# A change to a kernel

A Trainium2 kernel in raw Bass. Each change is traced through the code before it is run; then its result is given, and at the end why.

## The inputs

From the reference program:

~~~python
D_MODEL = 1024
BATCH = 1
SEQ = 1024
DEPTH = 1
DEC_BATCH = 8
DEC_SEQ = 1
PAST_LEN = 1024
PAGE_SIZE = 128
H_A = 4
DK_A = 32
DV_A = 64
GATE_RANK = 16
GATE_TAU = 16.0
GLA_CHUNK = 64
H_D = 12
DH_D = 64
DIL_CONFIGS = ((128, 1), (512, 4), (2048, 16))
MAX_WINDOW = 2048
N_BUCKETS = 32
MAX_DISTANCE = 2048
N_EXPERTS = 16
N_EXPERT_GROUPS = 4
TOP_K = 2
D_FF_EXPERT = 512
EPS = 1e-6
MIX_WIDTH = H_A * DV_A + H_D * DH_D
PROJ_SIZES = (H_A * DK_A, H_A * DK_A, H_A * DV_A, GATE_RANK, H_A * DV_A, H_D * DH_D, H_D * DH_D, H_D * DH_D)
D_IN = sum(PROJ_SIZES)
kernel_name = "hymba_gla_dilated_moe_step"
_drawn_inputs = setup_inputs
def setup_inputs(seed: int = 0) -> dict:
    key = jax.random.key(seed)
    ks = jax.random.split(key, 32)
    f32 = jnp.float32
    win = min(MAX_WINDOW, PAST_LEN)
    def nrm(k, shape, s):
        return jax.random.normal(k, shape, f32) * s
    return {
        "x_prompt": nrm(ks[0], (BATCH, SEQ, D_MODEL), 1.0),
        "x_sample": nrm(ks[1], (DEC_BATCH, DEC_SEQ, D_MODEL), 1.0),
        "state_gla": nrm(ks[2], (DEPTH, DEC_BATCH, H_A, DK_A, DV_A), 1.0),
        "cache_win_k": nrm(ks[3], (DEPTH, DEC_BATCH, win, H_D, DH_D), 1.0),
        "cache_win_v": nrm(ks[4], (DEPTH, DEC_BATCH, win, H_D, DH_D), 1.0),
        "c_prompt": nrm(ks[5], (BATCH, D_MODEL), 1.0),
        "c_sample": nrm(ks[6], (DEC_BATCH, D_MODEL), 1.0),
        "w_ada": nrm(ks[7], (DEPTH, D_MODEL, 6 * D_MODEL), 0.3 * D_MODEL ** -0.5),
        "b_ada": nrm(ks[8], (DEPTH, 6 * D_MODEL), 0.02),
        "norm1_g": 1.0 + nrm(ks[9], (DEPTH, D_MODEL), 0.02),
        "norm2_g": 1.0 + nrm(ks[10], (DEPTH, D_MODEL), 0.02),
        "w_in": nrm(ks[11], (DEPTH, D_MODEL, D_IN), D_MODEL ** -0.5),
        "w_gate_up": nrm(ks[12], (DEPTH, GATE_RANK, H_A * DK_A), GATE_RANK ** -0.5),
        "b_gate": nrm(ks[13], (DEPTH, H_A * DK_A), 0.1),
        "gla_norm_g": 1.0 + nrm(ks[14], (DEPTH, H_A * DV_A), 0.02),
        "w_o": nrm(ks[15], (DEPTH, MIX_WIDTH, D_MODEL), MIX_WIDTH ** -0.5),
        "rel_bias": nrm(ks[16], (N_BUCKETS, H_D), 0.5),
        "router_w": nrm(ks[17], (D_MODEL, N_EXPERTS), D_MODEL ** -0.5),
        "router_b": nrm(ks[18], (N_EXPERTS,), 0.01),
        "moe_w_gate": nrm(ks[19], (DEPTH, N_EXPERTS, D_MODEL, D_FF_EXPERT), D_MODEL ** -0.5),
        "moe_w_up": nrm(ks[20], (DEPTH, N_EXPERTS, D_MODEL, D_FF_EXPERT), D_MODEL ** -0.5),
        "moe_w_down": nrm(ks[21], (DEPTH, N_EXPERTS, D_FF_EXPERT, D_MODEL), D_FF_EXPERT ** -0.5),
        "final_norm_g": 1.0 + nrm(ks[22], (D_MODEL,), 0.02),
    }
def setup_inputs(seed=0):
    import zlib
    import numpy as np
    out = dict(_drawn_inputs(seed))
    spreads = {}
    factors = {'cache_win_k': 3.79,
     'cache_win_v': 3.056,
     'gla_norm_g': 38.232,
     'rel_bias': 3.68,
     'final_norm_g': 7.814,
     'norm2_g': 4.261}
    for name, (base, spread) in spreads.items():
        noise = np.random.default_rng([zlib.crc32(name.encode()), seed]).standard_normal(out[name].shape)
        drawn = base * np.exp(spread * noise) if base else spread * noise
        out[name] = __import__('jax').numpy.asarray(drawn.astype(out[name].dtype))
    for name, factor in factors.items():
        out[name] = (out[name] * factor).astype(out[name].dtype)
    return out
~~~

## The kernel

This version passes the check below. Parts that the changes do not touch are left out, as marked.

~~~python
import concourse.bass as bass
from concourse import mybir
from contextlib import ExitStack
F32 = mybir.dt.float32
F16 = mybir.dt.float16
I32 = mybir.dt.int32
U32 = mybir.dt.uint32
ALU = mybir.AluOpType
ACT = mybir.ActivationFunctionType
AX_X = mybir.AxisListType.X
P = 128
D = 1024
KC = D // P
S = 1024
NB = 8
PT = S // P
NT = PT + 1
TOK = S + NB
HA, DK, DV = 4, 32, 64
# ... lines 20 to 23 left out
QW = HD * DH
NE, NG, PG = 16, 4, 4
# ... lines 26 to 31 stand in the diff
GN = S + P - 1
CK = 256
NEG = -1e30
WS = 1024.0
# ... lines 36 to 46 left out
A_SMALL = (CONST_COLS + 31) // 32 * 32
A_MOD = A_SMALL + 1184
# ... lines 49 to 56 left out
A_STAGE = ARENA - 3 * PIECE
class Steps:
    def __init__(self, eng, sem):
        self.eng, self.sem, self.n, self.at, self.turn, self.per = eng, sem, 0, 0, None, 0
    def value(self):
        return self.n if self.turn is None else self.turn * self.per + self.n
    def done(self, ins, wait=True):
        ins.then_inc(self.sem, 1)
        self.n += 1
        if wait:
            self.eng.wait_ge(self.sem, self.value())
    def enter(self, turn, per):
        self.turn, self.per, self.at = turn, per, self.n
    def leave(self, turns):
        assert self.n - self.at == self.per, (self.n - self.at, self.per)
        self.turn = None
        self.n = self.at + turns * self.per
def build(nc, x_prompt, x_sample, state_gla, cache_win_k, cache_win_v, c_prompt, c_sample, w_ada, b_ada, norm1_g,
# ... lines 75 to 79 left out
    yp = y_prompt.rearrange("a s d -> (a s) d")
    ys = y_sample.rearrange("a s d -> (a s) d")
# ... lines 82 to 96 left out
    slot_rows = nc.dram_tensor("slot_rows", [SLOTS, D], F32, kind="Internal").ap()
    with ExitStack() as ctx:
        def sem(name):
            return ctx.enter_context(nc.semaphore(name))
        arena = ctx.enter_context(nc.sbuf_tensor("arena", [P, ARENA], F32))
        banks = ctx.enter_context(nc.psum_tensor("banks", [P, 8 * 512], F32))
        ids = ctx.enter_context(nc.sbuf_tensor("ids", [P, 2 * NT + NT + 2], U32))
        etab = ctx.enter_context(nc.sbuf_tensor("etab", [1, NE + 1], I32))
        gidx = ctx.enter_context(nc.sbuf_tensor("gidx", [P, 1], U32))
        def V(off, cols, rows=P):
            return arena[0:rows, off:off + cols]
        def C(name, rows=P):
            o, w = _cols[name]
            return V(A_CONST + o, w, rows)
        def bank(b, cols=512, rows=P, n=1):
            return banks[0:rows, 512 * b:512 * b + cols]
# ... lines 113 to 136 left out
        ss, rs = V(o_ss, NT * HA), V(o_rs, NT * HA)
        den, mx, nmx = V(o_den, 2 * PT), V(o_mx, 2), V(o_nmx, 2)
        rden = V(o_rden, 2 * PT)
        w12 = V(o_w12, 2 * NT)
        mod = V(A_MOD, 6 * D, 33)
        SH1, SC1, G1, SH2, SC2, G2 = range(6)
# ... lines 143 to 145 left out
        def modrow(i, rows=33):
            return mod[0:rows, i * D:(i + 1) * D]
        def rows_of(t):
            return P if t < PT else NB
# ... lines 150 to 219 left out
        xr = [V(a1 + s * D, D) for s in range(2)]; a1 += 2 * D
# ... lines 221 to 223 left out
        bcG1, bcA2, bcS2 = (V(a1 + i * D, D) for i in range(3)); a1 += 3 * D
# ... lines 225 to 232 left out
        sco, sel, msel, tA, tB, one1, one2, both = (R(RE) for _ in range(8))
# ... lines 234 to 241 left out
        X1 = V(A_X1, NT * D).rearrange("p (t n) -> p t n", t=NT)
        g2b = V(A_G2, D)
        m0 = A_MOE
        w_hi, w_lo = [], []
        for s in range(2):
# ... lines 247 to 252 stand in the diff
        assert m0 + 3 * FF <= A_STAGE
        stage = [V(A_STAGE + r * PIECE, PIECE) for r in range(3)]
        xg = V(A_MOD, D)
        xgTh = V(A_MOD + D, D // 2).bitcast(F16).rearrange("p (k n) -> p k n", k=KC)
# ... lines 257 to 272 stand in the diff
        cum_ps = sem("cum_ps"); edec_ok = sem("edec_ok"); scaled_ok = sem("scaled_ok"); gT_ps = sem("gT_ps")
        k2T_ok = sem("k2T_ok"); q4T_ok = sem("q4T_ok"); blk_ok = sem("blk_ok"); att_ps = sem("att_ps")
# ... lines 275 to 286 left out
        ohb_ok = sem("ohb_ok"); qb_ps = sem("qb_ps"); slog_ok = sem("slog_ok"); sprod = sem("sprod")
        selfd_ok = sem("selfd_ok"); slT_ps = sem("slT_ps"); smax_ok = sem("smax_ok"); sexp_ok = sem("sexp_ok")
# ... lines 289 to 307 stand in the diff
        @block.sync
        def _(sp):
# ... lines 310 to 314 left out
            def load_ada(j, s):
                sp.dma_start(wa[s], w_ada_v[:, :, bass.ds(j * 512, 512)]).then_inc(ada_in[s], 16)
                sp.dma_start(ba[s], b_ada[0:1, bass.ds(j * 512, 512)].partition_broadcast(33)).then_inc(ada_in[s], 16)
            for s in range(3):
                load_ada(s, s)
            sp.dma_start(nrm[:, 0:D], norm1_g[0:1, :].partition_broadcast(33)).then_inc(vec_in, 16)
            sp.dma_start(nrm[:, D:2 * D], norm2_g[0:1, :].partition_broadcast(33)).then_inc(vec_in, 16)
            sp.dma_start(gng, gla_norm_g[0:1, :].partition_broadcast(P)).then_inc(vec_in, 16)
            sp.dma_start(V(o_wgu, P, RANK), w_gate_up[0]).then_inc(vec_in, 16)
            sp.dma_start(arena[RANK:RANK + 1, o_wgu:o_wgu + P], b_gate[0:1, :]).then_inc(vec_in, 16)
            rb_v = router_b.rearrange("(a n) -> a n", a=1)
            sp.dma_start(V(o_rb, NE), rb_v.partition_broadcast(P)).then_inc(vec_in, 16)
            with sp.Fori(0, 3) as i:
                for s in range(3):
                    sp.wait_ge(ada_added, i * 3 + (s + 1))
                    sp.nop(nofuse=True)
                    load_ada(i * 3 + (s + 3), s)
            for t in range(NT):
                if t >= 2:
                    sp.wait_ge(hT_ps, t - 1)
                sp.dma_start(xt[t % 2][0:rows_of(t)], xp[t * P:(t + 1) * P] if t < PT else xs).then_inc(x_in[t % 2], 16)
# ... lines 336 to 350 left out
            def load_w(c):
                for g in range(3):
                    sp.dma_start(wP[:, :, g], w_pair[:, :, g, bass.ds(c * P, P)]).then_inc(wP_in, 16)
# ... lines 354 to 357 left out
            def pair_dmas(c, last, more):
                sp.wait_ge(qkv_ok, c * NT + NT)
                sp.nop(nofuse=True)
                sp.dma_start(kp_v[:, :, bass.ds(c * P, P)], qkv[:, 0:PT, 128:256]).then_inc(kv_out, 16)
                sp.dma_start(vp_v[:, :, bass.ds(c * P, P)], qkv[:, 0:PT, 256:384]).then_inc(kv_out, 16)
# ... lines 363 to 380 left out
            for h in range(2):
                sp.dma_start(slot_rows[NE * P:, 512 * h:512 * h + 512].rearrange("(t p) n -> p t n", p=P),
                             zeros.unsqueeze(1).broadcast_to([P, MT - NE, 512])).then_inc(rows_zero, 16)
# ... lines 384 to 388 left out
            sp.wait_ge(rows_zero, 32)
# ... lines 390 to 393 left out
            def load_cache(dst, src, b, s_in):
                sp.dma_start(dst[:, 0], src[b, 896:1024]).then_inc(s_in, 16)
                sp.dma_start(dst[0:96, 1], src[b, 512:896].rearrange("(n r) d -> n r d", r=4)[:, 0]).then_inc(s_in, 16)
                sp.dma_start(dst[96:128, 1], src[b, 0:512].rearrange("(n r) d -> n r d", r=16)[:, 0]).then_inc(s_in, 16)
# ... lines 398 to 405 left out
            def load_piece(e, p):
                if p < 4:
                    src = (wg_flat, wu_flat)[p // 2][bass.ds(e * D + (p % 2) * (D // 2), D // 2), :]
                else:
                    src = wd_flat[bass.ds(e * FF + (p % 2) * (FF // 2), FF // 2), :]
                n = FF if p < 4 else D
                sp.dma_start(stage[p % 3].rearrange("p (k n) -> p k n", n=n), src.rearrange("(k p) n -> p k n", p=P))\
                  .then_inc(piece_in[p % 3], 16)
            sp.dma_start(wO, w_o_v).then_inc(wO_in, 16)
# ... lines 415 to 454 stand in the diff
            stage_end(pool, 0)
# ... lines 456 to 461 left out
            def keep_values(c):
                pool.wait_ge(oT_ps, c + 1)
                pool.wait_ge(qkv_ok, c * NT + NT)
                pool.nop(nofuse=True)
                nc.gpsimd.tensor_copy(vcur, qkv[:, 0:PT, 256:384]).then_inc(v_ok, 1)
            with pool.Fori(0, PAIRS - 1) as c:
                keep_values(c)
# ... lines 469 to 480 stand in the diff
                n = rows_of(t)
                for j in range(2):
# ... lines 483 to 493 stand in the diff
                pool.wait_ge(gi_in, t * 16 + 16)
# ... lines 495 to 509 stand in the diff
            A = nc.scalar.activation
            eps = C("eps")
            act.wait_ge(const_in, 16)
            act.wait_ge(crow_in, 48)
            A(csig, crow, ACT.Exp, scale=-1.0).then_inc(neg_exp_c, 1)
            act.wait_ge(csT_ps, 1)
            A(csT.rearrange("p k m -> p (k m)"), bank(7, KC * 33), ACT.Copy).then_inc(csT_ok, 1)
            for t in range(NT):
# ... lines 518 to 524 stand in the diff
                    A(hTh[:, :, (t - 1) * P:t * P], banks[:, 512 * b:512 * b + 1024].rearrange("p (k n) -> p k n", k=KC),
                      ACT.Copy).then_inc(hT_hi, 1)
            act.wait_ge(hT_ps, NT)
            A(hTh[:, :, S:TOK], bank(2 * (PT % 2), KC * NB).rearrange("p (k n) -> p k n", k=KC), ACT.Copy).then_inc(hT_hi, 1)
            stage_end(act, 0)
            act.wait_ge(wG_in, 32)
            A(wGh, wG, ACT.Copy, scale=WS).then_inc(whi_ok, 1)
            for t in range(NT):
                n = rows_of(t)
                act.wait_ge(gproj_ps, t + 1)
                A(proj[0:n, t, 0:512], bank(4 + 2 * (t % 2), 512, n), ACT.Copy, scale=1.0 / WS).then_inc(gprojA, 1)
# ... lines 536 to 542 left out
            A(sT1, sT1, ACT.Ln, bias=C("one", NB)).then_inc(lnz_ok, 1)
            act.wait_ge(cum_ps, 1)
            ed = Steps(act, edec_ok)
            ed.done(A(E[0], banks[:, 0:D], ACT.Exp), wait=False)
            ed.done(A(E[1], banks[:, 0:D], ACT.Exp, scale=-1.0), wait=False)
            ed.done(A(E[2], banks[:, 1024:1024 + D], ACT.Exp), wait=False)
            ed.done(A(E[3], banks[:, 2048:2048 + D], ACT.Exp), wait=False)
            ed.done(A(eblast, bank(6, PT), ACT.Exp), wait=False)
            ed.done(A(sA, sL, ACT.Exp), wait=False)
            act.wait_ge(gT_ps, 1)
            A(k2T, banks[:, 0:D], ACT.Copy).then_inc(k2T_ok, 1)
            for t in range(PT):
# ... lines 555 to 557 left out
                A(attS[t % 2], bank(t % 2), ACT.Copy).then_inc(att_cp, 1)
                act.wait_ge(og_ps, t + 1)
                A(oG[:, t], bank(2 + t % 2, 256), ACT.Copy).then_inc(og_cp, 1)
            act.wait_ge(so_ps, 1)
            act.wait_ge(cleared, 5)
            A(oG[0:NB, PT], bank(0, 256, NB), ACT.Copy).then_inc(og_cp, 1)
# ... lines 564 to 567 left out
            A(rs, ss, ACT.Sqrt, scale=1.0 / DV, bias=eps).then_inc(ostd_ok, 1)
            A(tG, proj[:, :, 528:784], ACT.Exp, scale=-1.0).then_inc(rexp_ok, 1)
            act.wait_ge(ogT_ps, 1)
            for c in range(2):
                lk.done(A(mixT[:, c, 0:S], banks[:, 1024 * c:1024 * c + D], ACT.Copy), wait=False)
                lk.done(A(mixT[:, c, S:TOK], bank(4 + c, NB), ACT.Copy), wait=False)
# ... lines 574 to 579 left out
            def store_qkv(c, t, b):
                n = rows_of(t)
                act.wait_ge(qkv_ps, c * NT + (t + 1))
                A(qkv[0:n, t], bank(b, 384, n), ACT.Copy, scale=1.0 / WS).then_inc(qkv_ok, 1)
            def store_kT(c):
                act.wait_ge(qkT_ps, c + 1)
                A(kT, banks[:, 1024:2048], ACT.Copy).then_inc(kT_ok, 1)
            def attend(c, last):
                act.wait_ge(qkv_ok, c * NT + NT)
                qs_ = qkv[0:NB, PT].rearrange("p (g n) -> p g n", g=3)
                A(sqk[:, :, bass.ds(c * P, P)], qs_[:, 0:2], ACT.Copy).then_inc(sq_ok, 1)
                A(sqv[:, bass.ds(c * P, P)], qs_[:, 2], ACT.Copy).then_inc(sq_ok, 1)
                def exp_tile(a):
# ... lines 593 to 596 left out
                    A(pB[a % 2][:, 0:n], sB[a % 2][:, 0:n], ACT.Exp, bias=nmx[:, a % 2:a % 2 + 1],
                      accum_out=den[:, a:a + 1]).then_inc(p_ok, 1)
                exp_tile(0)
                for a in range(16):
# ... lines 601 to 606 left out
                    A(pTB[a % 2][:, 0:n], bank(4, n), ACT.Copy).then_inc(pt0_ok, 1)
# ... lines 608 to 620 left out
                A(mixT[:, bass.ds(c + 2, 1), 0:512].rearrange("p a (t n) -> p (a t) n", t=4),
                  bank(4).rearrange("p (t n) -> p t n", t=4)[:, :, ::-1], ACT.Copy).then_inc(pair_act, 1)
# ... lines 623 to 632 left out
            A(srow, srow, ACT.Exp, bias=V(o_stat + 1, 1, NB * HD), accum_out=V(o_stat + 2, 1, NB * HD)).then_inc(sexp_ok, 1)
            act.wait_ge(spT_ps, 1)
            lk.done(A(spT.rearrange("p c n -> p (c n)"), bank(6, 192), ACT.Copy), wait=False)
            A(pselfT, bank(7, NB * HD, NB), ACT.Copy).then_inc(spT_ok, 1)
# ... lines 637 to 645 stand in the diff
                w = n
                A(h2T[:, :, 0:w], banks[:, 2048:2048 + KC * w].rearrange("p (k n) -> p k n", k=KC), ACT.Copy).then_inc(h2T_ok, 1)
            act.wait_ge(lr_ps, NT)
# ... lines 649 to 667 stand in the diff
                A(hidTh.rearrange("p k n -> p (k n)"), bank(4), ACT.Copy).then_inc(hidT_hi, 1)
                high_rows(t + 1)
                split(2)
                split(3)
                act.wait_ge(y_ps, t + 1)
                act.wait_ge(yrow_out, t * 16 + 16)
                A(yM[:, 0:512], bank(5), ACT.Copy, scale=1.0 / WS).then_inc(yA_cp, 1)
                act.wait_ge(yA_cp, t + 2)
                act.wait_ge(yB_cp, t + 2)
                act.dma_start(slot_rows[bass.ds(t * P, P), :], yM).then_inc(yrow_out, 16)
                split(4)
                split(5)
            def expert(e, s, last):
                start = act.value_load(etab[0:1, bass.ds(e, 1)], min_val=0, max_val=MT - 1)
                end = act.value_load(etab[0:1, bass.ds(e + 1, 1)], min_val=1, max_val=MT)
                tile(start, (lambda p: None) if last else (lambda p: split_piece(e + 1, 1 - s, p)))
# ... lines 684 to 691 stand in the diff
                expert(i * 2 + 1, 1, False)
            expert(NE - 2, 0, False)
            expert(NE - 1, 1, True)
# ... lines 695 to 705 stand in the diff
            lk = Steps(dve, dve_link)
            cl = Steps(dve, cleared)
# ... lines 708 to 723 left out
            with dve.Fori(0, 4) as i:
                ad.enter(i, 3)
                for s in range(3):
                    dve.wait_ge(ada_ps, i * 3 + (s + 1))
                    ad.done(v.tensor_tensor(mod[:, bass.ds(i * 1536 + s * 512, 512)], bank(4 + s, 512, 33), ba[s], ALU.add), wait=False)
                ad.leave(4)
            dve.wait_ge(ada_added, 12)
            dve.wait_ge(vec_in, 96)
            mo = Steps(dve, mod_ok)
            mo.done(v.scalar_tensor_tensor(out=modrow(SC1), in0=modrow(SC1), scalar=1.0, in1=nrm[:, 0:D], op0=ALU.add, op1=ALU.mult))
            mo.done(v.scalar_tensor_tensor(out=modrow(SC2), in0=modrow(SC2), scalar=1.0, in1=nrm[:, D:2 * D], op0=ALU.add, op1=ALU.mult))
            def low_hT(t):
                n, b = rows_of(t), 2 * (t % 2)
                dve.wait_ge(hT_hi, t + 1)
                v.tensor_tensor(hTl[:, :, t * P:t * P + n], banks[:, 512 * b:512 * b + KC * n].rearrange("p (k n) -> p k n", k=KC),
                                hTh[:, :, t * P:t * P + n], ALU.subtract).then_inc(hT_ok, 1)
# ... lines 740 to 752 stand in the diff
            stage_end(dve, 0)
# ... lines 754 to 758 left out
            v.scalar_tensor_tensor(out=wGl, in0=wG, scalar=WS, in1=wGh, op0=ALU.mult, op1=ALU.subtract).then_inc(wlo_ok, 1)
            for t in range(NT):
                n = rows_of(t)
                dve.wait_ge(gproj_ps, t + 1)
                v.tensor_scalar(proj[0:n, t, 512:GW], bank(5 + 2 * (t % 2), GW - 512, n), 1.0 / WS, None, ALU.mult).then_inc(gprojB, 1)
# ... lines 764 to 907 left out
            v.tensor_tensor(selfd.rearrange("p (b h) -> p b h", b=NB), selfl.unsqueeze(1).broadcast_to([NB, NB, HD]),
                            C("diag8", NB).rearrange("p (b h) -> p b h", b=NB), ALU.mult).then_inc(selfd_ok, 1)
            for b in range(NB):
# ... lines 911 to 918 left out
                v.tensor_reduce(lg[:, :, HD * b:HD * b + HD], prod.rearrange("p (c h d) -> p c h d", c=2, h=HD), AX_X,
                                ALU.add).then_inc(slog_ok, 1)
            dve.wait_ge(slT_ps, 1)
            n = NB * HD
            lk.done(v.scalar_tensor_tensor(out=srow[:, 0:CK], in0=bank(4, CK, n), scalar=DH ** -0.5, in1=sbias[:, 0:CK],
                                           op0=ALU.mult, op1=ALU.add), wait=False)
# ... lines 925 to 932 left out
            v.tensor_tensor(pself, srow[:, CK:CK + 1].broadcast_to([n, NB]), C("seq8", n), ALU.mult).then_inc(sp_ok, 1)
# ... lines 934 to 938 left out
            for t in range(NT):
# ... lines 940 to 960 stand in the diff
            bcE = lambda a, k: a.unsqueeze(2).broadcast_to([P, a.shape[1], k])
            dve.wait_ge(rexp2, 2)
            lk.done(v.tensor_scalar(sco, sco, 1.0, None, ALU.add))
            lk.done(v.reciprocal(sco, sco))
            lk.done(v.tensor_tensor(v3(sel), v3(sco), V(o_rb, NE).unsqueeze(1).broadcast_to([P, NT, NE]), ALU.add))
            p6 = pair6.rearrange("p (g j) -> p g j", j=6)
            s4 = v4(sel)
            lk.done(v.tensor_tensor(p6[:, :, 0:3], s4[:, :, 0:3], s4[:, :, 1:4], ALU.add), wait=False)
            lk.done(v.tensor_tensor(p6[:, :, 3:5], s4[:, :, 0:2], s4[:, :, 2:4], ALU.add), wait=False)
# ... lines 970 to 1014 left out
            lk.done(v.tensor_tensor(cE, tE.unsqueeze(1).broadcast_to([P, NE, NE]), C("before").rearrange("p (e f) -> p e f", e=NE), ALU.mult))
# ... lines 1016 to 1020 left out
            for j, one in enumerate((one1, one2)):
                lk.done(v.tensor_tensor(tA, rank, one, ALU.mult))
                lk.done(v.tensor_reduce(sl[:, :, j:j + 1], v3(tA), AX_X, ALU.add))
            lk.done(v.tensor_copy(ids[:, 0:2 * NT], slotf))
            lk.done(v.tensor_copy(ids[:, 2 * NT:3 * NT], C("tokid")))
# ... lines 1026 to 1068 stand in the diff
                tile(start, (lambda p: None) if last else (lambda p: split_piece(e + 1, 1 - s, p)))
# ... lines 1070 to 1077 stand in the diff
                expert(i * 2 + 1, 1, False)
            expert(NE - 2, 0, False)
            expert(NE - 1, 1, True)
# ... lines 1081 to 1098 stand in the diff
            pe.wait_ge(const_in, 16)
            pe.wait_ge(crow_in, 48)
            pe.wait_ge(cleared, 2)
            pe.wait_ge(bias_ps, 1)
            oh, ohs = C("oh", 33), C("ohs", 33)
# ... lines 1104 to 1112 left out
            with pe.Fori(0, 4) as i:
# ... lines 1114 to 1116 left out
                        last = mm(bank(4 + s, 512, 33), csT[:, k], wa[s][:, k], start=(k == 0), stop=(k == KC - 1))
                    last.then_inc(ada_ps, 1)
# ... lines 1119 to 1125 stand in the diff
                for k in range(KC):
                    last = tr(banks[:, 512 * b + n * k:512 * b + n * k + n], xt[t % 2][0:n, k * P:(k + 1) * P], ident[0:n, 0:n])
                last.then_inc(hT_ps, 1)
            stage_end(pe, 0)
            def products(out, t, wh, wl, ks, first, last):
                n = rows_of(t)
# ... lines 1132 to 1155 left out
            pe.wait_ge(vec_in, 96)
# ... lines 1157 to 1310 left out
            mm(bank(5, 1, n), selfd, C("ones", NB)[:, 0:1], start=True, stop=True).then_inc(slT_ps, 1)
# ... lines 1312 to 1328 left out
            pe.wait_ge(wO_in, 32)
# ... lines 1330 to 1336 stand in the diff
                        last = mm(bank(b + h, 512, n), mixT[:, k, t * P:t * P + n], wO[:, k, 512 * h:512 * h + 512], start=(k == 0), stop=(k == KC - 1))
# ... lines 1338 to 1344 stand in the diff
                    last = tr(banks[:, 2048 + n * k:2048 + n * k + n], h2[t % 2][0:n, k * P:(k + 1) * P], ident[0:n, 0:n])
# ... lines 1346 to 1358 left out
            mm(bank(1, RE), C("ones"), both, start=True, stop=True).then_inc(rank_ps, 1)
# ... lines 1360 to 1374 left out
            def tile(t, s, e):
# ... lines 1376 to 1382 stand in the diff
                pe.wait_ge(hid_ok, t + 1)
                for k in range(4):
                    last = tr(bank(4)[:, k * P:(k + 1) * P], hid[:, k * P:(k + 1) * P], ident)
# ... lines 1386 to 1392 stand in the diff
                    last = pairs(bank(5 + h), hidTh, hidTl, lambda k: w_hi[s][2][:, k * D + h * 512:k * D + h * 512 + 512],
                                 lambda k: w_lo[s][2][:, k * D + h * 512:k * D + h * 512 + 512], range(4))
                last.then_inc(y_ps, 1)
            def expert(e, s):
                start = pe.value_load(etab[0:1, bass.ds(e, 1)], min_val=0, max_val=MT - 1)
                end = pe.value_load(etab[0:1, bass.ds(e + 1, 1)], min_val=1, max_val=MT)
                tile(start, s, e)
                with pe.If(end - start - 1):
                    with pe.Fori(start + 1, end) as t:
                        tile(t, s, None)
# ... lines 1403 to 1444 left out
    put("before", np.tile((np.arange(NE)[None, :] < np.arange(NE)[:, None]).reshape(1, -1), (P, 1)))
# ... lines 1446 to 1474 left out
~~~

## The check

Each version is built for the chip and then run in the instruction-level simulator with its race detector on. The run must end, and the outputs must be finite and agree with the reference within bounds. A version can fail by a data race, a semaphore race, a deadlock, NaN or inf, wrong values, a read of memory that it has not written, or a refusal by the build. The simulator fills memory that was never written with NaN and refuses most reads of bytes that still belong to an earlier tile.

## Change 1, to the kernel above

~~~diff
--- before.py
+++ after.py
@@ -26,6 +26,9 @@
 FF = 512
 MT = 2 * TOK // P + NE
 SLOTS = MT * P
+YS = 4
+DVE_PIECES = (0, 2, 3, 5)
+POOL_PIECES = (1, 4)
 PIECE = 2048
 EPS = 1e-6
 X_LOADS = ((NT + 1) // 2, NT // 2)
@@ -247,6 +250,7 @@
             for parts in (w_hi, w_lo):
                 parts.append([V(m0 + i * PIECE, PIECE).bitcast(F16) for i in range(3)])
                 m0 += 3 * PIECE
+        gmin = V(A_MOD + 4 * D, FF)
         sg, hid = V(m0, FF), V(m0 + FF, FF)
         hidTh = V(m0 + 2 * FF, FF // 2).bitcast(F16).rearrange("p (k n) -> p k n", k=4)
         hidTl = V(m0 + 2 * FF + FF // 2, FF // 2).bitcast(F16).rearrange("p (k n) -> p k n", k=4)
@@ -257,16 +261,17 @@
         xgTl = V(A_MOD + D + D // 2, D // 2).bitcast(F16).rearrange("p (k n) -> p k n", k=KC)
         yM = V(A_MOD + 2 * D, D)
         c0 = A_MOE
-        yA = [V(c0 + s * D, D) for s in range(2)]
-        yB = [V(c0 + (2 + s) * D, D) for s in range(2)]
-        fng = V(c0 + 4 * D, D)
-        sqj3 = V(c0 + 5 * D, D)
+        yA = [V(c0 + s * D, D) for s in range(YS)]
+        yB = [V(c0 + (YS + s) * D, D) for s in range(YS)]
+        sqj3 = V(c0 + 2 * YS * D, D)
+        fng = V(A_MOD + 3 * D, D)
         const_in = sem("const_in"); crow_in = sem("crow_in"); vec_in = sem("vec_in")
         cleared = sem("cleared"); neg_exp_c = sem("neg_exp_c"); silu_c = sem("silu_c"); csT_ps = sem("csT_ps")
         csT_ok = sem("csT_ok"); ada_in = [sem(f"ada_in{s}") for s in range(3)]; ada_ps = sem("ada_ps")
-        ada_added = sem("ada_added"); mod_ok = sem("mod_ok"); bc1_ok = sem("bc1_ok"); bc2_ok = sem("bc2_ok")
+        ada_added = sem("ada_added"); mod_ok = sem("mod_ok"); bc_ok = sem("bc_ok")
         bias_ps = sem("bias_ps"); bias_ok = sem("bias_ok")
-        x_in = [sem(f"x_in{s}") for s in range(2)]; x_ssq = sem("x_ssq"); h_ok = sem("h_ok"); hT_ps = sem("hT_ps")
+        x_in = [sem(f"x_in{s}") for s in range(2)]; rms_ok = sem("rms_ok"); norm_ok = sem("norm_ok");
+        hT_ps = sem("hT_ps")
         hT_ok = sem("hT_ok"); act_link = sem("act_link"); dve_link = sem("dve_link"); pool_link = sem("pool_link")
         wG_in = sem("wG_in"); gproj_ps = sem("gproj_ps"); gprojA = sem("gprojA"); gprojB = sem("gprojB")
         gl_ps = sem("gl_ps"); gl_ok = sem("gl_ok"); z_ps = sem("z_ps"); lnz_ok = sem("lnz_ok"); loga_ok = sem("loga_ok")
@@ -289,19 +294,24 @@
         sp_ok = sem("sp_ok"); spT_ps = sem("spT_ps"); spT_ok = sem("spT_ok"); sov_ps = sem("sov_ps")
         smix_ok = sem("smix_ok")
         wO_in = sem("wO_in")
-        op_ps = sem("op_ps"); x1_ok = sem("x1_ok"); x1_std = sem("x1_std"); h2_ok = sem("h2_ok")
+        op_ps = sem("op_ps"); res_ok = sem("res_ok")
         h2_out = [sem(f"h2_out{s}") for s in range(2)]; h2T_ps = sem("h2T_ps"); h2T_ok = sem("h2T_ok"); lr_ps = sem("lr_ps")
         rexp2 = sem("rexp2"); both_ok = sem("both_ok"); rank_ps = sem("rank_ps"); route_ok = sem("route_ok")
         zero_ok = sem("zero_ok"); st_zero = sem("st_zero"); st_out = sem("st_out")
         gi_in = sem("gi_in"); xg_in = sem("xg_in"); piece_in = [sem(f"piece_in{r}") for r in range(3)]
-        phi_ok = sem("phi_ok"); plo_ok = sem("plo_ok")
+        phi_ok = sem("phi_ok"); plo_dve = sem("plo_dve"); plo_pool = sem("plo_pool")
+        gabs_ok = sem("gabs_ok"); gln_ok = sem("gln_ok"); gsub_ok = sem("gsub_ok"); ya_sc = sem("ya_sc")
         xgT_ps = sem("xgT_ps"); xgT_hi = sem("xgT_hi"); xgT_ok = sem("xgT_ok"); g_ps = sem("g_ps"); u_ps = sem("u_ps")
         gexp_ok = sem("gexp_ok"); hid_ok = sem("hid_ok"); hidT_ps = sem("hidT_ps"); hidT_hi = sem("hidT_hi")
         hidT_ok = sem("hidT_ok"); y_ps = sem("y_ps"); yA_cp = sem("yA_cp"); yB_cp = sem("yB_cp"); yrow_out = sem("yrow_out")
-        ya_in = [sem(f"ya_in{s}") for s in range(2)]; mix_link = sem("mix_link"); rows_zero = sem("rows_zero"); x2_ok = sem("x2_ok"); x2_std = sem("x2_std")
-        y_ok = sem("y_ok"); y_out = [sem(f"y_out{s}") for s in range(2)]
+        ya_in = [sem(f"ya_in{s}") for s in range(YS)]; mix_link = sem("mix_link"); rows_zero = sem("rows_zero")
+        y_out = [sem(f"y_out{s}") for s in range(YS)]
         stage_done = sem("stage_done")
         block = ctx.enter_context(nc.Block())
+        def low_made(eng, e, p):
+            for done, mine in ((plo_dve, DVE_PIECES), (plo_pool, POOL_PIECES)):
+                if p in mine:
+                    eng.wait_ge(done, e * len(mine) + (mine.index(p) + 1))
         def stage_end(eng, i):
             eng.drain().then_inc(stage_done, 1)
             eng.wait_ge(stage_done, 5 * (i + 1))
@@ -415,40 +425,42 @@
             sp.dma_start(rw, router_w.rearrange("(k p) n -> p k n", p=P)).then_inc(wO_in, 16)
             for t in range(NT):
                 if t >= 2:
-                    sp.wait_ge(x1_ok, t - 1)
+                    sp.wait_ge(res_ok, t - 1)
                 sp.dma_start(xr[t % 2][0:rows_of(t)], xp[t * P:(t + 1) * P] if t < PT else xs).then_inc(x_in[t % 2], 16)
                 if t >= 1:
-                    sp.wait_ge(h2_ok, t)
+                    sp.wait_ge(norm_ok, NT + t)
                     sp.dma_start(h2_rows[(t - 1) * P:t * P], h2[(t - 1) % 2]).then_inc(h2_out[(t - 1) % 2], 16)
-            sp.wait_ge(h2_ok, NT)
+            sp.wait_ge(norm_ok, 2 * NT)
             sp.dma_start(h2_rows[S:TOK], h2[PT % 2][0:NB]).then_inc(h2_out[PT % 2], 16)
             for p in range(3):
                 load_piece(0, p)
+            sp.dma_start(fng, final_norm_g.rearrange("(a n) -> a n", a=1).partition_broadcast(P)).then_inc(vec_in, 16)
             sp.wait_ge(zero_ok, 1)
             sp.dma_start(slot_token.rearrange("(p n) a -> p (n a)", p=P), zero_i.bitcast(U32)).then_inc(st_zero, 16)
             sp.wait_ge(h2_out[0], 16 * ((NT + 1) // 2))
             sp.wait_ge(h2_out[1], 16 * (NT // 2))
             sp.wait_ge(st_zero, 16)
+            def load_next(e, p):
+                low_made(sp, e, p)
+                sp.nop(nofuse=True)
+                load_piece(e + (p + 3) // 6, (p + 3) % 6)
+            for p in range(6):
+                load_next(0, p)
             stage_end(sp, 4)
-            with sp.Fori(0, NE - 1) as e:
+            with sp.Fori(1, NE - 1) as e:
                 for p in range(6):
-                    sp.wait_ge(plo_ok, e * 6 + (p + 1))
-                    sp.nop(nofuse=True)
-                    load_piece(e + (p + 3) // 6, (p + 3) % 6)
-            for p in range(3, 6):
-                sp.wait_ge(plo_ok, (NE - 1) * 6 + p - 2)
-                load_piece(NE - 1, p)
+                    load_next(e, p)
+            for p in range(3):
+                load_next(NE - 1, p)
             stage_end(sp, 5)
-            sp.dma_start(fng, final_norm_g.rearrange("(a n) -> a n", a=1).partition_broadcast(P)).then_inc(vec_in, 16)
             for t in range(NT):
-                sp.wait_ge(y_ok, t + 1)
-                sp.dma_start(yp[t * P:(t + 1) * P] if t < PT else ys, yA[t % 2][0:rows_of(t)]).then_inc(y_out[t % 2], 16)
-            sp.wait_ge(y_out[0], 16 * ((NT + 1) // 2))
-            sp.wait_ge(y_out[1], 16 * (NT // 2))
+                sp.wait_ge(norm_ok, 2 * NT + t + 1)
+                sp.dma_start(yp[t * P:(t + 1) * P] if t < PT else ys, yA[t % YS][0:rows_of(t)]).then_inc(y_out[t % YS], 16)
+            for s in range(YS):
+                sp.wait_ge(y_out[s], 16 * ((NT - s + YS - 1) // YS))
         @block.gpsimd
         def _(pool):
-            pl = Steps(pool, pool_link)
-            bc = Steps(pool, bc1_ok)
+            bc = Steps(pool, bc_ok)
             pool.wait_ge(mod_ok, 2)
             bc.done(nc.gpsimd.partition_broadcast(bcA1, modrow(SC1)[32:33]), wait=False)
             bc.done(nc.gpsimd.partition_broadcast(bcS1, modrow(SH1)[32:33]), wait=False)
@@ -469,12 +481,21 @@
             keep_values(PAIRS - 1)
             stage_end(pool, 2)
             stage_end(pool, 3)
-            b2 = Steps(pool, bc2_ok)
-            b2.done(nc.gpsimd.partition_broadcast(bcG1, modrow(G1)[32:33]), wait=False)
-            b2.done(nc.gpsimd.partition_broadcast(bcA2, modrow(SC2)[32:33]), wait=False)
-            b2.done(nc.gpsimd.partition_broadcast(bcS2, modrow(SH2)[32:33]), wait=False)
-            b2.done(nc.gpsimd.partition_broadcast(g2b, modrow(G2)[32:33]), wait=False)
+            bc.done(nc.gpsimd.partition_broadcast(bcG1, modrow(G1)[32:33]), wait=False)
+            bc.done(nc.gpsimd.partition_broadcast(bcA2, modrow(SC2)[32:33]), wait=False)
+            bc.done(nc.gpsimd.partition_broadcast(bcS2, modrow(SH2)[32:33]), wait=False)
+            bc.done(nc.gpsimd.partition_broadcast(g2b, modrow(G2)[32:33]), wait=False)
             nc.gpsimd.memset(zero_i, 0.0).then_inc(zero_ok, 1)
+            def split_piece(e, s, p):
+                pool.wait_ge(phi_ok, e * 6 + (p + 1))
+                pool.nop(nofuse=True)
+                part = slice((p % 2) * PIECE, (p % 2 + 1) * PIECE)
+                nc.gpsimd.tensor_scalar(stage[p % 3], stage[p % 3], WS, None, ALU.mult).then_inc(pool_link, 1)
+                pool.wait_ge(pool_link, e * len(POOL_PIECES) + (POOL_PIECES.index(p) + 1))
+                pool.nop(nofuse=True)
+                nc.gpsimd.tensor_tensor(w_lo[s][p // 2][:, part], stage[p % 3], w_hi[s][p // 2][:, part],
+                                        ALU.subtract).then_inc(plo_pool, 1)
+            split_piece(0, 0, POOL_PIECES[0])
             pool.wait_ge(st_zero, 16)
             pool.wait_ge(route_ok, 1)
             for t in range(NT):
@@ -483,11 +504,11 @@
                     nc.gpsimd.indirect_dma_start(
                         slot_token, bass.IndirectOffsetOnAxis(ap=ids[0:n, 2 * t + j:2 * t + j + 1], axis=0),
                         ids[0:n, 2 * NT + t:2 * NT + t + 1], None).then_inc(st_out, 16)
+            split_piece(0, 0, POOL_PIECES[1])
             pool.wait_ge(st_out, 32 * NT)
             stage_end(pool, 4)
             pool.wait_ge(route_ok, 1)
-            tiles = pool.value_load(etab[0:1, NE:NE + 1], min_val=NE, max_val=MT)
-            with pool.Fori(0, tiles + 1) as t:
+            def gather(t):
                 pool.wait_ge(xgT_ps, t + 1)
                 pool.nop(nofuse=True)
                 pool.dma_start(gidx[:], slot_token[bass.ds(t * P, P), :]).then_inc(gi_in, 16)
@@ -495,15 +516,31 @@
                 pool.nop(nofuse=True)
                 nc.gpsimd.indirect_dma_start(
                     xg, None, h2_rows, bass.IndirectOffsetOnAxis(ap=gidx[:], axis=0)).then_inc(xg_in, 16)
+            def expert(e, s, last):
+                start = pool.value_load(etab[0:1, bass.ds(e, 1)], min_val=0, max_val=MT - 1)
+                end = pool.value_load(etab[0:1, bass.ds(e + 1, 1)], min_val=1, max_val=MT)
+                gather(start + 1)
+                if not last:
+                    for p in POOL_PIECES:
+                        split_piece(e + 1, 1 - s, p)
+                with pool.If(end - start - 1):
+                    with pool.Fori(start + 1, end) as t:
+                        gather(t + 1)
+            gather(0)
+            with pool.Fori(0, NE // 2 - 1) as i:
+                expert(i * 2, 0, False)
+                expert(i * 2 + 1, 1, False)
+            expert(NE - 2, 0, False)
+            expert(NE - 1, 1, True)
             stage_end(pool, 5)
             for t in range(NT):
                 n = rows_of(t)
-                if t >= 2:
-                    pool.wait_ge(y_out[t % 2], 16 * (t // 2))
+                if t >= YS:
+                    pool.wait_ge(y_out[t % YS], 16 * (t // YS))
                 for j, dst in ((0, yA), (1, yB)):
                     nc.gpsimd.indirect_dma_start(
-                        dst[t % 2][0:n], None, slot_rows,
-                        bass.IndirectOffsetOnAxis(ap=ids[0:n, 2 * t + j:2 * t + j + 1], axis=0)).then_inc(ya_in[t % 2], 16)
+                        dst[t % YS][0:n], None, slot_rows,
+                        bass.IndirectOffsetOnAxis(ap=ids[0:n, 2 * t + j:2 * t + j + 1], axis=0)).then_inc(ya_in[t % YS], 16)
         @block.scalar
         def _(act):
             lk = Steps(act, act_link)
@@ -518,7 +555,7 @@
                 n = rows_of(t)
                 act.wait_ge(x_in[t % 2], 16 * (t // 2 + 1))
                 lk.done(A(sqj[0:n], xt[t % 2][0:n], ACT.Square, accum_out=ss[0:n, t:t + 1]))
-                A(rs[0:n, t:t + 1], ss[0:n, t:t + 1], ACT.Sqrt, scale=1.0 / D, bias=eps[0:n]).then_inc(x_ssq, 1)
+                A(rs[0:n, t:t + 1], ss[0:n, t:t + 1], ACT.Sqrt, scale=1.0 / D, bias=eps[0:n]).then_inc(rms_ok, 1)
                 if t >= 1:
                     act.wait_ge(hT_ps, t)
                     b = 2 * ((t - 1) % 2)
@@ -637,9 +674,9 @@
             stage_end(act, 3)
             for t in range(NT):
                 n = rows_of(t)
-                act.wait_ge(x1_ok, t + 1)
+                act.wait_ge(res_ok, t + 1)
                 lk.done(A(sqj2[0:n], X1[0:n, t], ACT.Square, accum_out=ss[0:n, t:t + 1]))
-                A(rs[0:n, t:t + 1], ss[0:n, t:t + 1], ACT.Sqrt, scale=1.0 / D, bias=eps[0:n]).then_inc(x1_std, 1)
+                A(rs[0:n, t:t + 1], ss[0:n, t:t + 1], ACT.Sqrt, scale=1.0 / D, bias=eps[0:n]).then_inc(rms_ok, 1)
                 act.wait_ge(h2T_ps, t + 1)
                 if t >= 1:
                     act.wait_ge(lr_ps, t)
@@ -649,19 +686,27 @@
             A(sco[:, 0:PT * NE], bank(6, PT * NE), ACT.Exp, scale=-1.0).then_inc(rexp2, 1)
             act.wait_ge(cleared, 7)
             A(sco[0:NB, PT * NE:RE], bank(7, NE, NB), ACT.Exp, scale=-1.0).then_inc(rexp2, 1)
+            def split_piece(e, s, p):
+                act.wait_ge(piece_in[p % 3], e * 32 + 16 * (p // 3 + 1))
+                A(w_hi[s][p // 2][:, (p % 2) * PIECE:(p % 2 + 1) * PIECE], stage[p % 3], ACT.Copy, scale=WS).then_inc(phi_ok, 1)
+            for p in range(6):
+                split_piece(0, 0, p)
             stage_end(act, 4)
             nc.scalar.sem_inc(yA_cp, 1)
             nc.scalar.sem_inc(yrow_out, 16)
             act.wait_ge(route_ok, 1)
-            def split_piece(e, s, p):
-                act.wait_ge(piece_in[p % 3], e * 32 + 16 * (p // 3 + 1))
-                A(w_hi[s][p // 2][:, (p % 2) * PIECE:(p % 2 + 1) * PIECE], stage[p % 3], ACT.Copy, scale=WS).then_inc(phi_ok, 1)
             def high_rows(t):
                 act.wait_ge(xgT_ps, t + 2)
                 A(xgTh.rearrange("p k n -> p (k n)"), banks[:, 0:D], ACT.Copy).then_inc(xgT_hi, 1)
             def tile(t, split):
                 act.wait_ge(g_ps, t + 1)
-                A(sg, bank(2), ACT.Exp, scale=-1.0 / WS).then_inc(gexp_ok, 1)
+                gl = Steps(act, gabs_ok)
+                gl.enter(t, 2)
+                gl.done(A(sg, bank(2), ACT.Abs, scale=1.0 / WS))
+                gl.done(A(sg, sg, ACT.Exp, scale=-1.0))
+                A(sg, sg, ACT.Ln, bias=C("one")).then_inc(gln_ok, 1)
+                act.wait_ge(gsub_ok, t + 1)
+                A(sg, sg, ACT.Exp).then_inc(gexp_ok, 1)
                 split(0)
                 split(1)
                 act.wait_ge(hidT_ps, t + 2)
@@ -684,8 +729,6 @@
                 with act.If(end - start - 1):
                     with act.Fori(start + 1, end) as t:
                         tile(t, lambda p: None)
-            for p in range(6):
-                split_piece(0, 0, p)
             high_rows(0)
             with act.Fori(0, NE // 2 - 1) as i:
                 expert(i * 2, 0, False)
@@ -695,11 +738,19 @@
             act.wait_ge(yrow_out, act.value_load(etab[0:1, NE:NE + 1], min_val=NE, max_val=MT) * 16 + 16)
             act.nop(nofuse=True)
             stage_end(act, 5)
-            for t in range(NT):
-                n = rows_of(t)
-                act.wait_ge(x2_ok, t + 1)
-                lk.done(A(sqj3[0:n], X1[0:n, t], ACT.Square, accum_out=ss[0:n, t:t + 1]))
-                A(rs[0:n, t:t + 1], ss[0:n, t:t + 1], ACT.Sqrt, scale=1.0 / D, bias=eps[0:n]).then_inc(x2_std, 1)
+            for t in range(NT + 1):
+                if t < NT:
+                    n = rows_of(t)
+                    act.wait_ge(ya_in[t % YS], 32 * (t // YS + 1))
+                    ya = yA[t % YS][0:n]
+                    A(ya, ya, ACT.Copy, scale=w12[0:n, 2 * t:2 * t + 1]).then_inc(ya_sc, 1)
+                if t == 0:
+                    continue
+                u = t - 1
+                n = rows_of(u)
+                act.wait_ge(res_ok, NT + t)
+                lk.done(A(sqj3[0:n], X1[0:n, u], ACT.Square, accum_out=ss[0:n, u:u + 1]))
+                A(rs[0:n, u:u + 1], ss[0:n, u:u + 1], ACT.Sqrt, scale=1.0 / D, bias=eps[0:n]).then_inc(rms_ok, 1)
         @block.vector
         def _(dve):
             v = nc.vector
@@ -740,13 +791,13 @@
             for t in range(NT):
                 n = rows_of(t)
                 x = xt[t % 2][0:n]
-                dve.wait_ge(x_ssq, t + 1)
+                dve.wait_ge(rms_ok, t + 1)
                 lk.done(v.reciprocal(rs[0:n, t:t + 1], rs[0:n, t:t + 1]))
                 if t == 0:
-                    dve.wait_ge(bc1_ok, 2)
+                    dve.wait_ge(bc_ok, 2)
                 ga, sh = (bcA1, bcS1) if t < PT else (modrow(SC1, NB), modrow(SH1, NB))
                 lk.done(v.scalar_tensor_tensor(out=x, in0=x, scalar=rs[0:n, t:t + 1], in1=ga, op0=ALU.mult, op1=ALU.mult))
-                v.tensor_tensor(x, x, sh, ALU.add).then_inc(h_ok, 1)
+                v.tensor_tensor(x, x, sh, ALU.add).then_inc(norm_ok, 1)
                 if t >= 1:
                     low_hT(t - 1)
             low_hT(PT)
@@ -940,21 +991,21 @@
                 n = rows_of(t)
                 dve.wait_ge(op_ps, t + 1)
                 if t == 0:
-                    dve.wait_ge(bc2_ok, 4)
+                    dve.wait_ge(bc_ok, 6)
                 dve.wait_ge(x_in[t % 2], 16 * (X_LOADS[t % 2] + t // 2 + 1))
                 g, ga, sh = (bcG1, bcA2, bcS2) if t < PT else (modrow(G1, NB), modrow(SC2, NB), modrow(SH2, NB))
                 b = 2 * (t % 2)
                 lk.done(v.tensor_tensor(X1[0:n, t], banks[0:n, 512 * b:512 * b + D], g, ALU.mult))
-                v.tensor_tensor(X1[0:n, t], X1[0:n, t], xr[t % 2][0:n], ALU.add).then_inc(x1_ok, 1)
-                dve.wait_ge(x1_std, t + 1)
+                v.tensor_tensor(X1[0:n, t], X1[0:n, t], xr[t % 2][0:n], ALU.add).then_inc(res_ok, 1)
+                dve.wait_ge(rms_ok, NT + t + 1)
                 lk.done(v.reciprocal(rs[0:n, t:t + 1], rs[0:n, t:t + 1]))
                 if t >= 2:
                     dve.wait_ge(h2_out[t % 2], 16 * (t // 2))
                     dve.wait_ge(h2T_ps, t - 1)
                 h = h2[t % 2][0:n]
                 lk.done(v.scalar_tensor_tensor(out=h, in0=X1[0:n, t], scalar=rs[0:n, t:t + 1], in1=ga, op0=ALU.mult, op1=ALU.mult))
-                v.tensor_tensor(h, h, sh, ALU.add).then_inc(h2_ok, 1)
-                dve.wait_ge(h2_ok, t + 1)
+                v.tensor_tensor(h, h, sh, ALU.add).then_inc(norm_ok, 1)
+                dve.wait_ge(norm_ok, NT + t + 1)
             cl.done(v.memset(sco[:, PT * NE:RE], 1.0), wait=False)
             v4 = lambda a: a.rearrange("p (t g e) -> p (t g) e", t=NT, g=NG)
             v3 = lambda a: a.rearrange("p (t e) -> p t e", t=NT)
@@ -1026,43 +1077,45 @@
             lk.done(v.tensor_copy(etab[0:1, 0:NE], offE[0:1]))
             lk.done(v.tensor_tensor(offE, offE, tE, ALU.add))
             v.tensor_copy(etab[0:1, NE:NE + 1], offE[0:1, NE - 1:NE]).then_inc(route_ok, 1)
+            def split_piece(e, s, p):
+                dve.wait_ge(phi_ok, e * 6 + (p + 1))
+                part = slice((p % 2) * PIECE, (p % 2 + 1) * PIECE)
+                v.scalar_tensor_tensor(out=w_lo[s][p // 2][:, part], in0=stage[p % 3], scalar=WS,
+                                       in1=w_hi[s][p // 2][:, part], op0=ALU.mult, op1=ALU.subtract).then_inc(plo_dve, 1)
+            for p in DVE_PIECES:
+                split_piece(0, 0, p)
             stage_end(dve, 4)
             nc.vector.sem_inc(yB_cp, 1)
             dve.wait_ge(route_ok, 1)
             first_link = lk.n
-            def split_piece(e, s, p):
-                dve.wait_ge(phi_ok, e * 6 + (p + 1))
-                part = slice((p % 2) * PIECE, (p % 2 + 1) * PIECE)
-                v.scalar_tensor_tensor(out=w_lo[s][p // 2][:, part], in0=stage[p % 3], scalar=WS,
-                                       in1=w_hi[s][p // 2][:, part], op0=ALU.mult, op1=ALU.subtract).then_inc(plo_ok, 1)
             def low_rows(t):
                 dve.wait_ge(xgT_hi, t + 1)
                 v.tensor_tensor(xgTl.rearrange("p k n -> p (k n)"), banks[:, 0:D], xgTh.rearrange("p k n -> p (k n)"),
                                 ALU.subtract).then_inc(xgT_ok, 1)
             def tile(t, split):
                 lk.n = first_link
-                lk.enter(t, 3)
+                lk.enter(t, 2)
+                dve.wait_ge(gabs_ok, t * 2 + 1)
+                lk.done(v.tensor_scalar(gmin, bank(2), 0.0, 1.0 / WS, ALU.min, ALU.mult))
+                dve.wait_ge(gln_ok, t + 1)
+                v.tensor_tensor(sg, gmin, sg, ALU.subtract).then_inc(gsub_ok, 1)
                 dve.wait_ge(gexp_ok, t + 1)
-                lk.done(v.tensor_scalar(sg, sg, 1.0, None, ALU.add))
-                lk.done(v.reciprocal(sg, sg))
                 lk.done(v.tensor_tensor(sg, sg, bank(2), ALU.mult))
-                split(0)
                 dve.wait_ge(u_ps, t + 1)
                 dve.wait_ge(hidT_ps, t + 1)
                 v.scalar_tensor_tensor(out=hid, in0=sg, scalar=1.0 / (WS * WS), in1=bank(3), op0=ALU.mult,
                                        op1=ALU.mult).then_inc(hid_ok, 1)
-                split(1)
+                split(DVE_PIECES[0])
                 dve.wait_ge(hidT_hi, t + 1)
                 v.tensor_tensor(hidTl.rearrange("p k n -> p (k n)"), bank(4), hidTh.rearrange("p k n -> p (k n)"),
                                 ALU.subtract).then_inc(hidT_ok, 1)
                 low_rows(t + 1)
-                split(2)
-                split(3)
+                split(DVE_PIECES[1])
+                split(DVE_PIECES[2])
                 dve.wait_ge(y_ps, t + 1)
                 dve.wait_ge(yrow_out, t * 16 + 16)
                 v.tensor_scalar(yM[:, 512:D], bank(6), 1.0 / WS, None, ALU.mult).then_inc(yB_cp, 1)
-                split(4)
-                split(5)
+                split(DVE_PIECES[3])
             def expert(e, s, last):
                 start = dve.value_load(etab[0:1, bass.ds(e, 1)], min_val=0, max_val=MT - 1)
                 end = dve.value_load(etab[0:1, bass.ds(e + 1, 1)], min_val=1, max_val=MT)
@@ -1070,8 +1123,6 @@
                 with dve.If(end - start - 1):
                     with dve.Fori(start + 1, end) as t:
                         tile(t, lambda p: None)
-            for p in range(6):
-                split_piece(0, 0, p)
             low_rows(0)
             with dve.Fori(0, NE // 2 - 1) as i:
                 expert(i * 2, 0, False)
@@ -1081,18 +1132,23 @@
             stage_end(dve, 5)
             lk = Steps(dve, mix_link)
             dve.wait_ge(vec_in, 112)
-            for t in range(NT):
-                n = rows_of(t)
-                ya, yb = yA[t % 2][0:n], yB[t % 2][0:n]
-                dve.wait_ge(ya_in[t % 2], 32 * (t // 2 + 1))
-                lk.done(v.tensor_scalar(ya, ya, w12[0:n, 2 * t:2 * t + 1], None, ALU.mult))
-                lk.done(v.scalar_tensor_tensor(out=ya, in0=yb, scalar=w12[0:n, 2 * t + 1:2 * t + 2], in1=ya, op0=ALU.mult, op1=ALU.add))
-                lk.done(v.tensor_tensor(ya, ya, g2b if t < PT else modrow(G2, NB), ALU.mult))
-                v.tensor_tensor(X1[0:n, t], X1[0:n, t], ya, ALU.add).then_inc(x2_ok, 1)
-                dve.wait_ge(x2_std, t + 1)
-                lk.done(v.reciprocal(rs[0:n, t:t + 1], rs[0:n, t:t + 1]))
-                v.scalar_tensor_tensor(out=ya, in0=X1[0:n, t], scalar=rs[0:n, t:t + 1], in1=fng[0:n], op0=ALU.mult,
-                                       op1=ALU.mult).then_inc(y_ok, 1)
+            for t in range(NT + 1):
+                if t < NT:
+                    n = rows_of(t)
+                    ya, yb = yA[t % YS][0:n], yB[t % YS][0:n]
+                    dve.wait_ge(ya_sc, t + 1)
+                    dve.wait_ge(ya_in[t % YS], 32 * (t // YS + 1))
+                    lk.done(v.scalar_tensor_tensor(out=ya, in0=yb, scalar=w12[0:n, 2 * t + 1:2 * t + 2], in1=ya, op0=ALU.mult, op1=ALU.add))
+                    lk.done(v.tensor_tensor(ya, ya, g2b if t < PT else modrow(G2, NB), ALU.mult))
+                    v.tensor_tensor(X1[0:n, t], X1[0:n, t], ya, ALU.add).then_inc(res_ok, 1)
+                if t == 0:
+                    continue
+                u = t - 1
+                n = rows_of(u)
+                dve.wait_ge(rms_ok, 2 * NT + t)
+                lk.done(v.reciprocal(rs[0:n, u:u + 1], rs[0:n, u:u + 1]))
+                v.scalar_tensor_tensor(out=yA[u % YS][0:n], in0=X1[0:n, u], scalar=rs[0:n, u:u + 1], in1=fng[0:n],
+                                       op0=ALU.mult, op1=ALU.mult).then_inc(norm_ok, 1)
         @block.tensor
         def _(pe):
             mm, tr = nc.tensor.matmul, nc.tensor.transpose
@@ -1119,7 +1175,7 @@
             pe.wait_ge(bias_ok, 3)
             for t in range(NT):
                 n = rows_of(t)
-                pe.wait_ge(h_ok, t + 1)
+                pe.wait_ge(norm_ok, t + 1)
                 if t >= 2:
                     pe.wait_ge(hT_ok, t - 1)
                 b = 2 * (t % 2)
@@ -1330,7 +1386,7 @@
             def project(t):
                 n = rows_of(t)
                 if t >= 2:
-                    pe.wait_ge(x1_ok, t - 1)
+                    pe.wait_ge(res_ok, t - 1)
                 b = 2 * (t % 2)
                 for h in range(2):
                     for k in range(KC):
@@ -1338,7 +1394,7 @@
                 last.then_inc(op_ps, 1)
             def route(t):
                 n = rows_of(t)
-                pe.wait_ge(h2_ok, t + 1)
+                pe.wait_ge(norm_ok, NT + t + 1)
                 if t >= 1:
                     pe.wait_ge(h2T_ok, t)
                 for k in range(KC):
@@ -1376,7 +1432,8 @@
                 pe.wait_ge(xgT_ok, t + 1)
                 for i, (b, sig) in enumerate(((2, g_ps), (3, u_ps))):
                     if e is not None:
-                        pe.wait_ge(plo_ok, e * 6 + (2 * i + 2))
+                        low_made(pe, e, 2 * i)
+                        low_made(pe, e, 2 * i + 1)
                     pairs(bank(b), xgTh, xgTl, lambda k: w_hi[s][i][:, k * FF:(k + 1) * FF],
                           lambda k: w_lo[s][i][:, k * FF:(k + 1) * FF], range(KC)).then_inc(sig, 1)
                 rows_T(t + 1)
@@ -1386,7 +1443,8 @@
                 last.then_inc(hidT_ps, 1)
                 pe.wait_ge(hidT_ok, t + 1)
                 if e is not None:
-                    pe.wait_ge(plo_ok, e * 6 + 6)
+                    low_made(pe, e, 4)
+                    low_made(pe, e, 5)
                 pe.wait_ge(yA_cp, t + 1)
                 pe.wait_ge(yB_cp, t + 1)
                 for h in range(2):
~~~

### Trace

1. Hunks in order.
- Constants: `YS = 4`, `DVE_PIECES`, `POOL_PIECES`.
- Arena: `gmin` at A_MOD+4D, 512 columns; `yA`, `yB` four slots each at A_MOE; `sqj3` at A_MOE+8192; `fng` at A_MOD+3D.
- Semaphores: eight merged into `rms_ok`, `norm_ok`, `res_ok`; `bc1_ok`/`bc2_ok` into `bc_ok`; `plo_ok` split in two; `gabs_ok`, `gln_ok`, `gsub_ok`, `ya_sc` new; `ya_in`, `y_out` have four each.
- `low_made` helper.
- sync: expert 0's remaining loads and `fng` move into stage 4; output waits changed.
- gpsimd: `split_piece` for pieces 1 and 4; gathers restructured per expert.
- scalar: expert 0 split in stage 4; Abs/Exp/Ln/Exp chain; scaling of `ya`.
- vector: four pieces, new sigmoid, skewed final loop.
- tensor: waits renamed.

2. Merged counters, NT = 9. `norm_ok` is raised only by DVE: 1..9 in stage 0, 10..18 in stage 4, 19..27 at the end. `route` waits `NT + t + 1` = 10 at t=0, 18 at t=8. sync at t=1 waits `NT + t` = 10, which is h2 of t=0; the last store waits 18. Outputs wait `2 * NT + t + 1` = 19..27. `rms_ok` is raised only by ACT; DVE waits 1..9, then 10..18, then `2 * NT + t` with t=1..9, thus 19..27. `res_ok` by DVE: 1..9, then 10..18; ACT waits `NT + t` for u = t-1, exact. `bc_ok`: 2, then 6, the waited totals. Each counter has one producer in order, so no foreign increment meets a wait.

3. `vec_in`: six early DMAs reach 96, and the seventh (`fng`) makes 112. It is issued in sync's stage 4, past the barriers behind the early waits for 96. Exact.

4. `fng` covers the SH2 columns, A_MOD+3D..4D. Last readers of SH2: `partition_broadcast(bcS2, ...)`, ordered by `dve.wait_ge(bc_ok, 6)`, and DVE's `tensor_tensor(h, h, sh, ...)` at t=8, which raises `norm_ok` to 18. sync waits 18 before the load. In stage 5, xg holds 0..D, xgTh/xgTl D..2D, yM 2D..3D, `gmin` 4D..4D+512. `modrow(G2, NB)` at 5D stays intact. Whether an unseen buffer uses rows 33 and up there in stage 4 is left out.

5. Piece protocol at e=0. sync loads pieces 0, 1, 2. ACT waits `piece_in[p]` 16 and raises `phi_ok` to 1, 2, 3. Pool piece 1 waits phi 2, multiplies `stage[1]` in place, waits `pool_link` 1, then writes w_lo. ACT's read of stage[1] finished with phi 2. DVE piece 0 gives `plo_dve` 1, and sync loads piece 3 to stage[0]. `plo_pool` 1 releases piece 4, `plo_dve` 2 piece 5. p=3: `plo_dve` 3 releases expert 1 piece 0; p=4: `plo_pool` 2; p=5: `plo_dve` 4. ACT's piece 3 waits piece_in[0] at 32. No cycle: DVE performs its pieces after routing, which needs no piece, Pool performs piece 4 after issuing its scatters, and the pieces wait only for earlier pieces.

6. Steady state: does Pool's w_lo write for e+1 hit a slot PE still reads for e-1? `gather(start+1)` waits `xgT_ps` start+2. ACT's `high_rows(t)` waits t+2 for rows_T(t), so start+2 means only rows_T(start), issued inside tile start-1; that alone does not protect the down weights of e-1. The write then waits phi for e+1 piece 1, and ACT makes it after `act.wait_ge(g_ps, t + 1)` at t=start. Since MATMULs complete in program order, as the Trainium skill's tensor engine page states, y of e-1 is finished. Closed by phi.

7. Deadlock for a multi-tile expert: Pool holds gather(start+2) until piece 4 of e+1. That needs phi 5 of e+1, from ACT's `split(4)` at the end of tile start. ACT needs y_ps of that tile, and PE there needs only gather(start+1), already issued. Piece 4's load needs Pool's piece 1, whose phi 2 follows ACT's `split(1)`. DVE's `split(2)`, `split(3)` follow low_rows; ACT's follow high_rows; nothing crosses. sync covers e=1..14, then pieces 3..5 of expert 15 by `load_next(NE - 1, p)`, p=0..2. Total gathers: 0, then start+1..end per expert, giving 0..tiles as before; the largest index remains MT.

8. `low_made` in PE: pieces 0, 1 before g wait `plo_dve` 4e+1 and `plo_pool` 2e+1; 2, 3 before u wait 4e+2, 4e+3; 4, 5 before y wait 2e+2, 4e+4. All six are covered.

9. Sigmoid: exp(min(g,0) − ln(1+exp(−|g|))) is 1/(1+exp(−g)). Bank 2 holds WS·g; `ACT.Abs, scale=1.0 / WS` and `gmin` scaled by 1/WS match. The last multiply keeps WS·g, and 1/(WS·WS) cancels both factors. Every argument is at most zero before the exponentials, so no overflow occurs.

10. Bank 2 access: ACT reads, then DVE waits `gabs_ok` 2t+1; ACT afterwards touches only sg. DVE's second read follows `gexp_ok`. PE is on bank 3 or others; its next bank 2 write needs `xgT_ok` t+2, which DVE raises after both reads. `gl.enter(t, 2)` waits 2t+1, 2t+2; `lk.enter(t, 2)` counts exactly two dones, first_link added. sg: DVE subtracts after `gln_ok`, ACT exponentiates after `gsub_ok`. Next tile's Abs needs g_ps, behind PE's hid_ok wait, hence behind the read of sg.

11. Final loop. Slot reuse: t=4 waits y_out[0] 16, t=8 waits 32. Final counts are 3, 2, 2, 2 stores. ACT iteration t scales ya, then waits `res_ok` NT+t, raised by DVE in iteration t-1; DVE iteration t needs ya_sc t+1, raised before that wait. No cycle. yA[u] gets its norm after its X1 addition. `w12` was written before the stage barriers. A per-partition scale pointer is a supported ACTIVATE operand by the Trainium skill's ScalarE page; in-place use is elementwise.

12. Pool operands are SBUF only: fp32 times constant, then fp32 minus fp16 into fp16. Each half waits on `pool_link`, index e·2+1 or +2. The removed `pl` has no printed user; lines 456 to 461 are left out.

13. Early expert 0 split writes A_MOE..A_MOE+12288 during stage 4 (w_hi[0], w_lo[0], 6144 each). Could that cover routing tables, h2 or zero_i? The base of a1 and the positions of mixT and wO are left out. ACT begins after `lr_ps` NT, by which time PE's reads of mixT, wO, rw and h2T are over. mixT and wO alone hold 8256+8192 = 16448 columns, more than 12288, so a layout with them lowest is safe. The printed lines do not show a clash.

14. Semaphores: nine added, six removed, net three more.

15. Forecast: every printed count and dependency closes. The riskiest access is the stage 4 write of w_hi[0]/w_lo[0], closed for matmul inputs by `act.wait_ge(lr_ps, NT)` and otherwise resting on unseen placement; a failure would be a data race there. A pass is expected.

Verdict before the run: it passes the check (chance of passing: 74 in 100).

### Result

The version passed the check.

## Why change 1 passed

A near version failed with a data race:

~~~text
PsumBankConflict: PSUM bank conflict (core 0): Activation READ(banks) and the earlier DVE READ(banks) both use PSUM bank 2, partitions 0-31, and nothing orders them: the earlier instruction is DVE instruction #854 and engine Activation is only synchronized with DVE instructions through #853.
[cut]
~~~

From that version to this one:

~~~diff
--- before.py
+++ after.py
@@ -1096,5 +1096,5 @@
                 lk.n = first_link
                 lk.enter(t, 2)
-                dve.wait_ge(g_ps, t + 1)
+                dve.wait_ge(gabs_ok, t * 2 + 1)
                 lk.done(v.tensor_scalar(gmin, bank(2), 0.0, 1.0 / WS, ALU.min, ALU.mult))
                 dve.wait_ge(gln_ok, t + 1)
~~~

Both engines already read the gate projection in PSUM bank 2 before the change, with DVE's read behind `gexp_ok`; the new sigmoid adds an earlier DVE read. ACT runs `gl.done(A(sg, bank(2), ACT.Abs, scale=1.0 / WS))`, and DVE takes `gmin` with `ALU.min` on the same bank. Both operations only read, yet the message treats two unordered reads of one bank as a conflict, and the Trainium skill's PSUM page counts reads against reads as collisions too.

The line that keeps them apart is `dve.wait_ge(gabs_ok, t * 2 + 1)`. `gl.enter(t, 2)` gives each tile two increments, so 2t+1 is reached when that tile's Abs completes. It waits for 1 at t=0 and 3 at t=1. DVE's second read, `lk.done(v.tensor_tensor(sg, sg, bank(2), ALU.mult))`, comes after `gexp_ok`, when ACT has moved on to `sg` alone.

The near version waited on `g_ps` at that place. That only proved the matmuls had finished, so both engines were released together. Its message, an Activation READ against an earlier DVE READ of bank 2 on partitions 0-31, with Activation synchronized only through DVE #853 and not #854, fits this pair. The instructions are not named, so the pair is likely the Abs and the `gmin` read. Neither version was run on a chip.

The trace in hindsight. Step 10 decided it: it orders DVE's `gmin` read behind the Abs by `gabs_ok` 2t+1, which is exactly what the near version lacked. Step 14 is false in "nine added, six removed": the change adds 14 semaphores (ten new names, two more each in `ya_in` and `y_out`) and removes 11, so its net of three stands. Step 13 rested on left-out lines: the base of `a1`, and the places and element types of `mixT` and `wO`, behind its 16448 columns. The pass settles that doubt, and the one in step 4 about unseen buffers under `fng`, for the simulator only.

To carry over. When a change gives a second engine a read of a PSUM bank, check that a semaphore orders it against the other engine's read, because waiting only for the producing matmul releases both readers at once.
